# A change to a kernel

A Trainium2 kernel in raw Bass. Each change is traced through the code before it is run; then its result is given, and at the end why.

## The inputs

From the reference program:

~~~python
D_MODEL = 1024
BATCH = 1
SEQ = 1024
DEPTH = 2
DEC_BATCH = 8
DEC_SEQ = 4
PAST_LEN = 8192
PAGE_SIZE = 128
MIX_WIDTH = D_MODEL
MLA_DIM = MIX_WIDTH // 2
RWKV_DIM = MIX_WIDTH // 4
CONV_DIM = MIX_WIDTH - MLA_DIM - RWKV_DIM
MLA_HEADS = 8
MLA_V_DIM = MLA_DIM // MLA_HEADS
MLA_NOPE_DIM = 64
MLA_ROPE_DIM = 32
MLA_Q_RANK = 192
MLA_KV_RANK = 128
ROPE_THETA = 10000.0
ATTN_SCALE = (MLA_NOPE_DIM + MLA_ROPE_DIM) ** -0.5
Q_BLOCK = 128
RWKV_HEAD_DIM = 64
RWKV_HEADS = RWKV_DIM // RWKV_HEAD_DIM
DECAY_LORA = 64
ICLR_LORA = 64
GATE_LORA = 128
GN_EPS = 64e-5
CONV_WIDTH = 3
MLA_PROJ = MLA_Q_RANK + MLA_KV_RANK + MLA_ROPE_DIM
RWKV_PROJ = 3 * RWKV_DIM + DECAY_LORA + ICLR_LORA + GATE_LORA
CONV_PROJ = 3 * CONV_DIM
IN_COLS = MLA_PROJ + RWKV_PROJ + CONV_PROJ
N_GROUPS = 4
EXPERTS_PER_GROUP = 8
N_EXPERTS = N_GROUPS * EXPERTS_PER_GROUP
TOP_K = 2
EXPERT_FF = 256
MOE_BLOCK = 128
ALPHA = (2 * DEPTH) ** 0.25
BETA = (8 * DEPTH) ** -0.25
LN_EPS = 1e-5
RMS_EPS = 1e-6
~~~

The reference program's inputs, by name, type and shape:

~~~text
x_prompt: float32 [1, 1024, 1024]
x_sample: float32 [8, 4, 1024]
cache_ckv: float32 [2, 640, 128, 128]
cache_krope: float32 [2, 640, 128, 32]
state_wkv: float32 [2, 8, 4, 64, 64]
state_shift: float32 [2, 8, 1024]
state_conv: float32 [2, 8, 2, 256]
page_table: int32 [8, 64]
ln_in_g: float32 [1024]
ln_in_b: float32 [1024]
w_in: float32 [2, 1024, 2144]
g_qn: float32 [2, 192]
w_uq: float32 [2, 192, 8, 96]
g_kvn: float32 [2, 128]
w_uk: float32 [2, 128, 8, 64]
w_uv: float32 [2, 128, 8, 64]
mu_shift: float32 [2, 1024]
w0: float32 [2, 256]
w_decay: float32 [2, 64, 256]
a0: float32 [2, 256]
w_iclr: float32 [2, 64, 256]
w_gate_out: float32 [2, 128, 256]
k_k: float32 [2, 256]
k_a: float32 [2, 256]
r_k: float32 [2, 4, 64]
lnx_g: float32 [2, 256]
lnx_b: float32 [2, 256]
conv_w: float32 [2, 3, 256]
w_out: float32 [2, 1024, 1024]
ln1_g: float32 [2, 1024]
ln1_b: float32 [2, 1024]
w_group_router: float32 [2, 1024, 4]
b_group_router: float32 [2, 4]
w_expert_router: float32 [2, 1024, 32]
b_expert_router: float32 [2, 32]
w_exp_gate: float32 [2, 32, 1024, 256]
w_exp_up: float32 [2, 32, 1024, 256]
w_exp_down: float32 [2, 32, 256, 1024]
ln2_g: float32 [2, 1024]
ln2_b: float32 [2, 1024]
~~~

## The kernel

This version passes the check below. Parts that the changes do not touch are left out, as marked.

~~~python
from contextlib import ExitStack
import math
import numpy as np
import concourse.bass as bass
from concourse import mybir
F32 = mybir.dt.float32
I32 = mybir.dt.int32
ACT = mybir.ActivationFunctionType
ALU = mybir.AluOpType
AX = mybir.AxisListType
ds = bass.ds
L, D, P = 2, 1024, 128
SEQ, NB, NT = 1024, 8, 4
NPT = SEQ // P
# ... lines 15 to 18 left out
QR, KR, RR = 192, 128, 32
NH = 8
MLA = QR + KR + RR
# ... lines 22 to 40 left out
LEAD = 2
LAST1, LAST2 = 4, 6
OUT_ORDER = list(range(NPT - 1)) + [NPT, NPT - 1]
C_ID, C_ONES, C_LT = 0, 128, 256
# ... lines 45 to 72 left out
V_END = 24
R_GQ, R_GKV, R_LXG, R_LXB, R_BR = 0, 192, 320, 576, 832
R_END = 868
# ... lines 76 to 83 left out
        same, b16 = r // chunk == q // chunk, r // 16 == q // 16
# ... lines 85 to 128 left out
        self.sem, self.count, self.made = sem, {}, 0
# ... lines 130 to 133 left out
    def at(self, stage, step):
        return self.count[stage, step]
# ... lines 136 to 141 left out
ACT_PROJ = ("n0 n1 n2 h0 n3 h1 n4 h2 n5 h3 n6 h4 n7 F0.8 n8 h5 F0.9 F0.10 F0.11 h6 F0.12 F0.13 h7 M0 M1 M2 M3 h8 "
            + " ".join(f"F1.{f}" for f in range(8, NF)) + " M4 M5 M6 M7 Ft M8 Fs").split()
DVE_PROJ = ("v0 v1 x0 v2 x1 v3 x2 v4 x3 F0.0 F0.1 v5 x4 F0.2 F0.3 v6 x5 F0.4 F0.5 v7 x6 F0.6 F0.7 v8 x7 x8 " + " ".join(f"F1.{f}" for f in range(8)) + " Fs").split()
# ... lines 145 to 166 stand in the diff
DVE_S1 = "sg ssx kk rows".split()
POOL_S1 = "rstd kkn".split()
# ... lines 169 to 261 left out
def build(nc, a, o, scratch):
    with ExitStack() as ctx:
        def sem(name):
            return ctx.enter_context(nc.semaphore(name))
        T = {n: Track(sem(n + "_done")) for n in "pe act dve pool pe_a act_a dve_a pool_a pe_b act_b dve_b pe_s act_s dve_s".split()}
        plan(T)
        pe_m, act_m, dve_m, pool_m, pe_a, act_a, dve_a, pool_a, pe_b, act_b, dve_b, pe_s, act_s, dve_s = T.values()
# ... lines 269 to 281 left out
        def sb(name, shape, dt=F32, scope=ctx):
            return scope.enter_context(nc.sbuf_tensor(name, shape, dt))
        cst = sb("cst", [P, C_END])
        ident, ones = cst[:, C_ID:C_ID + P], cst[:, C_ONES:C_ONES + P]
        vec, vech, omu = sb("vec", [P, V_END]), sb("vech", [P, 6]), sb("omu", [P, 8])
        rows = sb("rows", [P, R_END])
        carry, xss, cvss, shp, cvs = sb("carry", [P, 16]), sb("xss", [P, 8, WS]), sb("cvss", [P, 6, WS]), sb("shp", [P, 8, WS]), sb("cvs", [P, 96])
        gates, m8, den, rden, negm = sb("gates", [P, 2, TILES]), sb("m8", [P, 8]), sb("den", [P, 8]), sb("rden", [P, 8]), sb("negm", [P, 8])
        gn, ss, bon = sb("gn", [P, 16]), sb("ss", [P, 4]), sb("bon", [P, 4])
# ... lines 291 to 307 left out
            tokm = sb("tokm", [P, 8, P], scope=s)
            xs, cvx, rowt = sb("xs", [P, 8, P], scope=s), sb("cvx", [P, 6, P + LEAD], scope=s), sb("rowt", [P, MLA], scope=s)
            cqT, ckvT, cs = sb("cqT", [P, 2, P], scope=s), sb("ckvT", [P, P], scope=s), sb("cs", [P, 64], scope=s)
            th, sg, gate = sb("th", [64, P], scope=s), sb("sg", [P, P], scope=s), sb("gate", [P, 256], scope=s)
# ... lines 312 to 316 left out
            kcat, vrow = sb("kcat", [96, 8, SEQ], scope=s), sb("vrow", [P, NPT, 512], scope=s)
# ... lines 318 to 326 left out
            wlora, wgate = sb("wlora", [P, 256], scope=s), sb("wgate", [P, 256], scope=s)
        with ExitStack() as s:
            w_out = sb("w_out", [P, 8, D], scope=s)
            o_mixT, o_h = ([sb(f"o_{n}{u}", [P, D], scope=s) for u in three] for n in ("mixT", "h"))
# ... lines 331 to 367 left out
        ps = ctx.enter_context(nc.psum_tensor("ps", [P, 4096], F32))
        pA, pB, pC, pD = (ps[:, 1024 * k:1024 * k + 1024] for k in range(4))
        bank = [ps[:, 512 * k:512 * k + 512] for k in range(8)]
        K, Q = bank[:4], bank[4:]
# ... lines 372 to 435 left out
                    sp.wait_ge(pe_a.sem, pe_a.at(before, "mlaT"))
                    sp.wait_ge(act_a.sem, act_a.at(before, "mlaT"))
                    sp.wait_ge(dve_a.sem, dve_a.at(before, "qr"))
# ... lines 439 to 449 left out
                    sp.wait_ge(pe_a.sem, pe_a.at(before, "tokm"))
# ... lines 451 to 536 left out
                sp.wait_ge(pe_b.sem, pe_b.at(("satt", l, NB - 1), "v3"))
# ... lines 538 to 579 left out
                pool.wait_ge(dve_a.sem, dve_a.at(k, "ssx"))
# ... lines 581 to 584 left out
                pool.wait_ge(dve_a.sem, dve_a.at(k, "kkx"))
# ... lines 586 to 589 left out
                pool.wait_ge(dve_a.sem, dve_a.at(k, "hnx"))
# ... lines 591 to 601 left out
                        pool.wait_ge(pe_b.sem, pe_b.at(("satt", l, b - 1), f"v{g}"))
# ... lines 603 to 605 left out
                            pool.wait_ge(dve_b.sem, dve_b.at(("satt", l, b - 1), f"r{g + 2}"))
# ... lines 607 to 706 left out
        def _(pe):
            def tr(out, in_, w=P):
                s = w if isinstance(w, slice) else slice(0, w)
                return pe.transpose(out, in_, ident[s, s])
            def mm(out, lhsT, rhs, start, stop):
                return pe.matmul(out, lhsT, rhs, start=start, stop=stop, skip_group_check=True)
# ... lines 713 to 788 left out
            class Tile:
                def __init__(self, l, i):
                    self.l, self.i, self.k = l, i, ("a", l, i)
                    self.sample = i == NPT
                    self.W = WS if self.sample else P
                    self.w = WS if self.sample else CH
# ... lines 795 to 800 stand in the diff
                    W = self.W
# ... lines 802 to 827 stand in the diff
                    if self.i in (0, NPT):
                        pe.wait_ge(act_a.sem, act_a.at(self.k, "gate"))
                    for f in range(2):
                        m = mm(K[2][:W, 256 + 2 * f:258 + 2 * f], t1[:, f, :W], cst[:, C_HSEL:C_HSEL + 2], True, True)
# ... lines 832 to 838 stand in the diff
                    mm(K[0][:W, 0:256], cqT[:, 0, :W], wuqr[:, 0, :], True, False)
                    self.done(mm(K[0][:W, 0:256], cqT[:, 1, :W], wuqr[:, 1, :], False, True), "q")
                def kkb(self):
                    W = self.W
                    pe.wait_ge(pool_a.sem, pool_a.at(self.k, "kkn"))
                    for h in range(RH):
                        f, s = h // 2, 64 * (h % 2)
# ... lines 846 to 853 stand in the diff
                def V(self):
                    pe.wait_ge(dve_a.sem, dve_a.at(self.k, "kk2"))
                    pe.wait_ge(act_a.sem, act_a.at(self.k, "gate"))
                    self.done(mm(K[2], ckvT[:], wuv[:], True, True), "V")
                def qlat(self):
                    pe.wait_ge(window_in, 48 * (self.l + 1))
                    pe.wait_ge(act_a.sem, act_a.at(self.k, "qn"))
                    pe.wait_ge(dve_a.sem, dve_a.at(self.k, "qn"))
# ... lines 862 to 864 left out
                def qrT(self):
                    W = self.W
                    pe.wait_ge(dve_a.sem, dve_a.at(self.k, "qr"))
                    if self.sample:
                        for h in range(NH):
                            m = tr(K[0][0:32, h * WS:h * WS + W], qr[:W, 32 * h:32 * h + 32], W)
                    else:
                        pe.wait_ge(act_a.sem, act_a.at(self.k, "qn"))
                        pe.wait_ge(dve_a.sem, dve_a.at(self.k, "qn"))
                        for h in range(NH):
                            m = mm(K[3 * (h // 4)][64:96, h % 4 * P:h % 4 * P + P], qr[:, 32 * h:32 * h + 32], ident, True, True)
                    self.done(m, "qrT")
                def new(self):
                    pe.wait_ge(act_a.sem, act_a.at(self.k, "qlat"))
                    pe.wait_ge(dve_a.sem, dve_a.at(self.k, "qrT"))
# ... lines 880 to 884 left out
                def tokm(self):
                    W = self.W
                    pe.wait_ge(dve_a.sem, dve_a.at(self.k, "rkv"))
                    if self.sample:
                        pe.wait_ge(act_a.sem, act_a.at(self.k, "qlat"))
                    else:
                        pe.wait_ge(act_a.sem, act_a.at(self.k, "V"))
                        pe.wait_ge(act_a.sem, act_a.at(self.k, "qrT"))
                    for q, src in enumerate((self.xs[:, 4:6, :], bt, kt, at_)):
                        for f in range(2):
                            m = tr(K23[:W, (2 * q + f) * P:(2 * q + f + 1) * P], src[:, f, :W])
# ... lines 896 to 910 left out
                def gramD(self):
                    if self.sample:
                        pe.wait_ge(dve_a.sem, dve_a.at(self.k, "qrT"))
# ... lines 914 to 919 stand in the diff
                    self.done(self.gram(2, 3), "gram23")
                def gram4(self):
                    pe.wait_ge(dve_a.sem, dve_a.at(self.k, "gram23"))
                    self.done(self.gram(4), "gram4")
                def sq(self, r):
# ... lines 925 to 928 left out
                    else:
                        pe.wait_ge(dve_a.sem, dve_a.at(self.k, "gramD"))
# ... lines 931 to 938 left out
                    pe.wait_ge(dve_a.sem, dve_a.at(self.k, f"rr{r - 1}" if r else "gram4"))
# ... lines 940 to 943 left out
                def off1(self):
# ... lines 945 to 949 left out
                def off2(self):
                    W = self.W
                    pe.wait_ge(act_a.sem, act_a.at(self.k, "off1"))
                    pe.wait_ge(dve_a.sem, dve_a.at(self.k, "off1"))
# ... lines 954 to 956 left out
                def mv(self):
# ... lines 958 to 964 left out
                def off3(self):
                    W = self.W
                    pe.wait_ge(act_a.sem, act_a.at(self.k, "off2"))
                    pe.wait_ge(dve_a.sem, dve_a.at(self.k, "off2"))
                    self.done(self.times(K[0], gXT, gR), "off3")
                def wt(self):
                    W = self.W
                    pe.wait_ge(dve_a.sem, dve_a.at(self.k, "off3"))
                    pe.wait_ge(act_a.sem, act_a.at(self.k, "mv"))
# ... lines 974 to 981 left out
                    pe.wait_ge(act_a.sem, act_a.at(self.k, "wt"))
                    pe.wait_ge(dve_a.sem, dve_a.at(self.k, "wt"))
                    if c:
                        pe.wait_ge(dve_a.sem, dve_a.at(self.k, "st0"))
# ... lines 986 to 1003 left out
                    pe.wait_ge(act_a.sem, act_a.at(self.k, "wt"))
# ... lines 1005 to 1019 left out
                def y_sample(self):
                    pe.wait_ge(dve_a.sem, dve_a.at(self.k, "u0"))
# ... lines 1022 to 1027 left out
                def st_sample(self):
                    pe.wait_ge(dve_a.sem, dve_a.at(self.k, "um"))
                    self.done(self.state_part(2, um, False), "st0")
# ... lines 1031 to 1036 stand in the diff
                    self.done(m, "mixT")
            class Att:
                def __init__(self, l, i):
                    self.l, self.i, self.k, self.nk = l, i, ("att", l, i), i + 1
                def done(self, m, step):
                    m.then_inc(pe_b.sem, pe_b.mark(self.k, step))
                def s(self, h):
                    keys = self.nk * P
                    if h == 0:
                        pe.wait_ge(act_a.sem, act_a.at(("a", self.l, self.i), "kn"))
                        pe.wait_ge(dve_a.sem, dve_a.at(("a", self.l, self.i), "kn"))
                        pe.wait_ge(act_a.sem, act_a.at(("a", self.l, self.i), "qrT"))
                    if self.nk > 4 and h:
                        pe.wait_ge(dve_b.sem, dve_b.at(self.k, f"s{h - 1}"))
                    elif h >= 2:
                        pe.wait_ge(dve_b.sem, dve_b.at(self.k, f"s{h - 2}"))
                    for at in range(0, keys, 512):
# ... lines 1054 to 1057 left out
                def pt(self, h, half):
                    if half and self.nk <= 4:
                        return
                    if half:
                        pe.wait_ge(act_b.sem, act_b.at(self.k, f"pt{h}.0"))
                    else:
                        pe.wait_ge(act_b.sem, act_b.at(self.k, f"p{h}"))
                        if h:
                            pe.wait_ge(act_b.sem, act_b.at(self.k, f"pt{h - 1}.{int(self.nk > 4)}"))
                    for k in range(4 * half, min(self.nk, 4 * half + 4)):
                        m = tr(Q[2][:, k % 4 * P:k % 4 * P + P], S_sb[h % 2][:, k * P:k * P + P])
                    self.done(m, f"pt{h}.{half}")
                def pv(self, p):
                    if p == 0:
                        pe.wait_ge(dve_b.sem, dve_b.at(("satt", self.l, self.i), "o3"))
# ... lines 1073 to 1084 left out
            class Sample:
# ... lines 1086 to 1088 left out
                def done(self, m, step):
                    m.then_inc(pe_b.sem, pe_b.mark(self.k, step))
# ... lines 1091 to 1122 left out
                def v(self, g):
                    out = Q[3][:, 256:384]
                    pe.wait_ge(dve_b.sem, dve_b.at(self.k, f"T{g}"))
                    if g:
                        pe.wait_ge(dve_b.sem, dve_b.at(self.k, f"o{g - 1}"))
                    for v in range(16):
                        r = slice(32 * (v % 4), 32 * (v % 4) + 32)
                        m = mm(out[r], pST[g % 2][:, 32 * v:32 * v + 32], ckvr[g][:, v, :], v < 4, v >= (12 if g else 13))
                    if g == 0:
                        m = mm(out[0:32], pnT[:], kvRs[:], False, True)
                    self.done(m, f"v{g}")
            class Nothing:
                def lora(self):
# ... lines 1136 to 1148 stand in the diff
                x.lora()
                x.mlaT()
# ... lines 1151 to 1197 left out
            def end_of_slot(x, y, b):
# ... lines 1199 to 1216 left out
                x.st(1)
                b.scores(7)
# ... lines 1219 to 1233 stand in the diff
                t.pv(0)
                t.pt(2, 0)
                x.qrT()
                t.pt(2, 1)
# ... lines 1238 to 1245 stand in the diff
                t.pt(4, 0)
                x.sq(0)
# ... lines 1248 to 1309 left out
            def last_slot(l, w, t):
                k = ("sfin", l)
                out = Output(l)
                def done(m, step):
                    m.then_inc(pe_s.sem, pe_s.mark(k, step))
                t.s(0)
                t.s(1)
                pe.wait_ge(dve_b.sem, dve_b.at(("satt", l, NB - 1), "o3"))
# ... lines 1318 to 1347 left out
                rank, chosen, before = Q[0], r_t[4], flat(r_sum)
# ... lines 1349 to 1435 left out
        def _(act):
            def cp(out, in_):
                return act.activation(out, in_, ACT.Copy)
            def load_x(l, t):
                src = a["x"] if l == 0 else xd
# ... lines 1441 to 1451 left out
            def transposed_rows(l, t):
                act.wait_ge(pe_m.sem, pe_m.at(("proj", l), f"h{t}"))
                src = ps[:, 1024 * (t % 2):1024 * (t % 2) + 1024].rearrange("p (k t) -> p k t", k=8)
# ... lines 1455 to 1525 left out
            class Tile:
                def __init__(self, l, i):
                    self.l, self.i, self.k = l, i, ("a", l, i)
                    self.sample = i == NPT
                    self.W = WS if self.sample else P
# ... lines 1531 to 1537 stand in the diff
                    W = self.W
# ... lines 1539 to 1547 left out
                    self.done(act.activation(sg[:, :W], self.xs[:, 7, :W], ACT.Tanh, scale=0.5), "th")
# ... lines 1549 to 1582 stand in the diff
                    act.wait_ge(dve_a.sem, dve_a.at(self.k, "logs"))
# ... lines 1584 to 1586 left out
                def qn(self):
                    W = self.W
                    act.wait_ge(pe_a.sem, pe_a.at(self.k, "q"))
                    dst = qcat[1] if self.sample else qcat[self.i % 2]
                    self.done(cp(dst[0:64].rearrange("p (h two) t -> p h two t", two=2)[:, :, 0, :W], v3(K[3], 4)[0:64, :, :W]), "qn")
                def kn(self):
                    act.wait_ge(pe_a.sem, pe_a.at(self.k, "kn"))
                    at = self.i * P
                    self.done(cp(kcat[0:64].rearrange("p (h two) t -> p h two t", two=2)[:, :, 0, at:at + P], v3(K[1], 4)[0:64]), "kn")
                def V(self):
                    act.wait_ge(pe_a.sem, pe_a.at(self.k, "V"))
                    self.done(cp(vrow[:, self.i, :], K[2]), "V")
                def qlat(self):
                    act.wait_ge(pe_a.sem, pe_a.at(self.k, "qlat"))
                    src = K[3][:, 0:NH * WS].rearrange("p (h b t) -> p b h t", h=NH, b=NB)
                    self.done(cp(qcurs[:].rearrange("p b (h t) -> p b h t", h=NH), src), "qlat")
                def qrT(self):
                    act.wait_ge(pe_a.sem, pe_a.at(self.k, "qrT"))
                    q = qcat[self.i % 2]
                    cp(q[64:96, 0:4, :], v3(K[0], 4)[64:96])
                    self.done(cp(q[64:96, 4:8, :], v3(K[3], 4)[64:96]), "qrT")
# ... lines 1608 to 1613 stand in the diff
                    act.wait_ge(pe_a.sem, pe_a.at(self.k, f"sq{r}"))
                    self.done(cp((gX if r % 2 == 0 else gD)[:W, :, :self.w], v3(K[0], 4)[:W, :, :self.w]), f"sq{r}")
                def off1(self):
                    W = self.W
                    act.wait_ge(pe_a.sem, pe_a.at(self.k, "off1"))
                    self.done(cp(gD[:W, :, :self.w], v3(K[0], 4)[:W, :, :self.w]), "off1")
                def mv(self):
                    W = self.W
                    act.wait_ge(pe_a.sem, pe_a.at(self.k, "mv"))
                    cp(bon[:W], K[1][:W, 256:260])
                    self.done(cp(mv[:W], K[1][:W, 0:256]), "mv")
                def off2(self):
                    W = self.W
                    act.wait_ge(pe_a.sem, pe_a.at(self.k, "off2"))
                    self.done(cp(gXT[:W, :, :self.w], v3(K[2], 4)[:W, :, :self.w]), "off2")
                def wt(self):
                    W = self.W
                    act.wait_ge(pe_a.sem, pe_a.at(self.k, "wt"))
# ... lines 1632 to 1636 left out
                def mixT(self):
                    W = self.W
                    act.wait_ge(pe_a.sem, pe_a.at(self.k, "mixT"))
                    act.wait_ge(mixC_out, 16 * self.n)
                    self.done(cp(mixC[:, 0:2, :W], v3(Q[2] if self.sample else K[1][:, 256:512], 2)[:, :, :W]), "mixT")
            class Att:
                def __init__(self, l, i):
                    self.l, self.i, self.k, self.nk = l, i, ("att", l, i), i + 1
                def done(self, m, step):
                    m.then_inc(act_b.sem, act_b.mark(self.k, step))
                def p(self, h):
                    keys = self.nk * P
                    act.wait_ge(dve_b.sem, dve_b.at(self.k, f"s{h}"))
                    self.done(act.activation(S_sb[h % 2][:, :keys], S_sb[h % 2][:, :keys], ACT.Exp, bias=negm[:, h:h + 1], scale=SCALE,
                                             accum_out=den[:, h:h + 1]), f"p{h}")
                def pt(self, h, half):
                    if half and self.nk <= 4:
                        return
                    n = min(self.nk - 4 * half, 4)
                    act.wait_ge(pe_b.sem, pe_b.at(self.k, f"pt{h}.{half}"))
                    self.done(cp(PT[:, h % 2, 4 * half:4 * half + n, :], v3(Q[2], n)), f"pt{h}.{half}")
# ... lines 1658 to 1660 left out
            class Sample:
                def __init__(self, l, b):
                    self.l, self.b, self.k = l, b, ("satt", l, b)
                def done(self, m, step):
                    m.then_inc(act_b.sem, act_b.mark(self.k, step))
# ... lines 1666 to 1668 left out
                def exp(self, g):
                    b, p = self.b, pS[g % 2]
                    act.wait_ge(dve_b.sem, dve_b.at(self.k, f"m{g}"))
                    act.activation(p, p, ACT.Exp, bias=sneg[:, g:g + 1], scale=SCALE, accum_out=sdg[:, g:g + 1] if g else sden[:, b:b + 1])
                    if g:
                        m = act.activation(fade[:, g:g + 1], sneg[:, g - 1:g], ACT.Exp, bias=sneg[:, g:g + 1], scale=-1.0)
                    else:
                        m = act.activation(pn[:], sns[:, b, :], ACT.Exp, bias=sneg[0:32, 0:1], scale=SCALE, accum_out=sdn[:, b:b + 1])
                    self.done(m, f"e{g}")
            class Nothing:
                def th(self):
                    pass
                def ssq(self):
                    pass
                def lora(self):
                    pass
                def mlaT(self):
# ... lines 1686 to 1695 stand in the diff
                x.ssq()
# ... lines 1697 to 1713 left out
            def first_slot(l):
# ... lines 1715 to 1726 left out
                x.sq(1)
# ... lines 1728 to 1745 stand in the diff
                x.qrT()
                t.pt(2, 1)
# ... lines 1748 to 1753 stand in the diff
                x.sq(0)
# ... lines 1755 to 1767 left out
            def end_of_slot(x, y, b):
# ... lines 1769 to 1774 stand in the diff
                b.keys(4)
# ... lines 1776 to 1784 left out
                b.keys(11)
# ... lines 1786 to 1792 stand in the diff
            class Output:
# ... lines 1794 to 1893 left out
        def _(dve):
# ... lines 1895 to 1936 left out
            def shift_feature(l, g, f):
                n = g * NF + f
                src, dst = bank[4 + n % 2], stage[n % 4]
# ... lines 1940 to 1986 left out
            class Tile:
# ... lines 1988 to 1995 left out
                def done(self, m, step):
                    m.then_inc(dve_a.sem, dve_a.mark(self.k, step))
                def pf(self, col, nf):
                    return bc(vec[:, col:col + nf], [P, nf, self.W])
                def sg(self):
                    W = self.W
                    dve.wait_ge(act_a.sem, act_a.at(self.k, "th"))
                    self.done(dve.tensor_scalar(sg[:, :W], sg[:, :W], 0.5, 0.5, ALU.mult, ALU.add), "sg")
                def kk(self):
                    W = self.W
                    tt(kk[:, :, :W], self.xs[:, 2:4, :W], self.pf(V_KK, 2), ALU.mult)
                    dve.drain()
                    self.done(tt(t1[:, :, :W], kk[:, :, :W], kk[:, :, :W], ALU.mult), "kk")
                def ssx(self):
                    W = self.W
                    dve.wait_ge(act_a.sem, act_a.at(self.k, "ssq"))
                    self.done(dve.tensor_scalar(ss[:W, 2:4], ss[:W, 0:2], 1e-6, None, ALU.add), "ssx")
                def rows(self):
                    W = self.W
                    tt(tmpr[:W, 0:32], rowt[:W, 320:352], cs[:W, 0:32], ALU.mult)
                    tt(tmpr[:W, 32:48], rowt[:W, 336:352], cs[:W, 32:48], ALU.mult)
                    tt(tmpr[:W, 48:64], rowt[:W, 320:336], cs[:W, 48:64], ALU.mult)
                    dve.drain()
                    tt(rowt[:W, 320:352], tmpr[:W, 0:32], tmpr[:W, 32:64], ALU.add)
                    dve.wait_ge(pool_a.sem, pool_a.at(self.k, "rstd"))
                    dve.scalar_tensor_tensor(rowt[:W, 0:QR], rowt[:W, 0:QR], ss[:W, 2:3], rows[:W, R_GQ:R_GQ + QR], ALU.mult, ALU.mult)
                    self.done(dve.scalar_tensor_tensor(rowt[:W, QR:QR + KR], rowt[:W, QR:QR + KR], ss[:W, 3:4], rows[:W, R_GKV:R_GKV + KR],
                                                       ALU.mult, ALU.mult), "rows")
                def kkx(self):
                    W = self.W
                    dve.wait_ge(pe_a.sem, pe_a.at(self.k, "kks"))
                    if self.sample:
                        dve.memset(qrbd[:], 0.0)
                        dve.drain()
# ... lines 2030 to 2038 stand in the diff
                            dve.tensor_tensor_scan(l1[:, f, :W], cst[:, C_SEG4:C_SEG4 + WS], lw[:, f, :W], 0.0, ALU.mult, ALU.add)
                    else:
                        dve.tensor_tensor_scan(flat(l1), cst[:, C_SEG:C_SEG + 2 * P], flat(lw), 0.0, ALU.mult, ALU.add)
                    dve.drain()
                    self.done(tt(l0[:, :, :W], l1[:, :, :W], lw[:, :, :W], ALU.subtract), "logs")
                def qn(self):
                    W = self.W
                    dve.wait_ge(pe_a.sem, pe_a.at(self.k, "q"))
                    dst = qcat[1] if self.sample else qcat[self.i % 2]
                    self.done(dve.tensor_copy(dst[0:64].rearrange("p (h two) t -> p h two t", two=2)[:, :, 1, :W], v3(K[3], 4)[64:128, :, :W]), "qn")
                def qr(self):
# ... lines 2050 to 2058 left out
                def kk2(self):
                    W = self.W
                    dve.wait_ge(pe_a.sem, pe_a.at(self.k, "kkb"))
                    self.done(tt(kk[:, :, :W], kk[:, :, :W], v3(K[2][:, 256:512], 2)[:, :, :W], ALU.mult), "kk2")
                def rkv(self):
# ... lines 2064 to 2067 left out
                    dve.wait_ge(act_a.sem, act_a.at(self.k, "exps"))
# ... lines 2069 to 2081 left out
                def kn(self):
                    dve.wait_ge(pe_a.sem, pe_a.at(self.k, "kn"))
                    at = self.i * P
                    self.done(dve.tensor_copy(kcat[0:64].rearrange("p (h two) t -> p h two t", two=2)[:, :, 1, at:at + P], v3(K[1], 4)[64:128]), "kn")
                def qrT(self):
                    dve.wait_ge(pe_a.sem, pe_a.at(self.k, "qrT"))
                    src = K[0][0:32, 0:NH * WS].rearrange("p (h b t) -> p b h t", h=NH, b=NB)
# ... lines 2089 to 2109 left out
                def gramD(self):
                    W = self.W
                    dve.wait_ge(pe_a.sem, pe_a.at(self.k, "gramD"))
# ... lines 2113 to 2118 left out
                def gram23(self):
                    dve.wait_ge(pe_a.sem, pe_a.at(self.k, "gram23"))
                    self.done(self.masked((gM, 2, 3), (gB, 3, 4)), "gram23")
                def gram4(self):
                    dve.wait_ge(pe_a.sem, pe_a.at(self.k, "gram4"))
# ... lines 2124 to 2133 left out
                def off1(self):
                    W = self.W
                    dve.wait_ge(pe_a.sem, pe_a.at(self.k, "off1"))
                    self.done(dve.tensor_copy(gDT[:W, :, :self.w], v3(K[1], 4)[:W, :, :self.w]), "off1")
                def off2(self):
                    W = self.W
                    dve.wait_ge(pe_a.sem, pe_a.at(self.k, "off2"))
# ... lines 2141 to 2144 left out
                    dve.wait_ge(pe_a.sem, pe_a.at(self.k, "off3"))
# ... lines 2146 to 2148 left out
                    dve.wait_ge(pe_a.sem, pe_a.at(self.k, "wt"))
                    self.done(dve.tensor_copy(u2[:W], K[3][:W, 0:256]), "wt")
# ... lines 2151 to 2156 left out
                    dve.wait_ge(pe_a.sem, pe_a.at(self.k, "u0"))
# ... lines 2158 to 2189 left out
                    dve.wait_ge(pe_a.sem, pe_a.at(self.k, "st0"))
# ... lines 2191 to 2232 left out
                def y(self):
                    W = self.W
                    y2 = yt[:W]
                    dve.tensor_copy(y2, K[0][:W, 128:384])
                    dve.drain()
                    ypairs = y2.rearrange("p (f a v) -> p a f v", f=2, a=2)
                    self.done(tt(ypairs, ypairs, by_pair(K23, 64)[:W], ALU.add), "y")
# ... lines 2240 to 2254 left out
                    self.done(dve.tensor_scalar(gn[:W, 8:12], gn[:W, 12:16], 1 / 64, 64e-5, ALU.mult, ALU.add), "hnx")
                def yn(self):
# ... lines 2257 to 2268 left out
                    dve.wait_ge(act_a.sem, act_a.at(self.k, "gate"))
                    self.done(tt(mix[:W], y2, (gate_s if self.sample else gate)[:W], ALU.mult), "yn")
            class Att:
                def __init__(self, l, i):
                    self.l, self.i, self.k, self.nk = l, i, ("att", l, i), i + 1
                def s(self, h):
# ... lines 2275 to 2278 left out
                    src = ps[:, 2048:2048 + keys] if self.nk > 4 else Q[h % 2][:, :keys]
# ... lines 2280 to 2289 left out
            class Sample:
# ... lines 2291 to 2297 left out
                        dve.wait_ge(pe_b.sem, pe_b.at(("satt", self.l, self.b - 1), f"s{g + 2}"))
# ... lines 2299 to 2320 left out
                def turned(self, g):
# ... lines 2322 to 2328 left out
                    dve.transpose(pST[g % 2], pS[g % 2]).then_inc(dve_b.sem, dve_b.mark(self.k, f"T{g}"))
                def o(self, g):
# ... lines 2331 to 2340 left out
                    m.then_inc(dve_b.sem, dve_b.mark(self.k, f"o{g}"))
            class Nothing:
                def sg(self):
                    pass
                def ssx(self):
                    pass
                def kk(self):
# ... lines 2348 to 2359 stand in the diff
                x.sg()
# ... lines 2361 to 2418 left out
                end_of_slot(x, z, b)
# ... lines 2420 to 2429 stand in the diff
                b.s(1)
# ... lines 2431 to 2440 left out
                b.o(1)
# ... lines 2442 to 2466 stand in the diff
                x.sq(0)
# ... lines 2468 to 2569 left out
                def done(m, step):
                    m.then_inc(dve_s.sem, dve_s.mark(k, step))
# ... lines 2572 to 2590 left out
                dve.wait_ge(pe_s.sem, pe_s.at(k, "wT"))
# ... lines 2592 to 2654 left out
                dve.scalar_tensor_tensor(rowA[:], own, float(SKIP), t_c, ALU.mult, ALU.add).then_inc(dve_m.sem, dve_m.mark(k_, "rows"))
# ... lines 2656 to 2808 left out
~~~

## The check

Each version is built for the chip and then run in the instruction-level simulator with its race detector on. The run must end, and the outputs must be finite and agree with the reference within bounds. A version can fail by a data race, a semaphore race, a deadlock, NaN or inf, wrong values, a read of memory that it has not written, or a refusal by the build. The simulator fills memory that was never written with NaN and refuses most reads of bytes that still belong to an earlier tile.

## Change 1, to the kernel above

~~~diff
--- before.py
+++ after.py
@@ -145,22 +145,22 @@
 PE_SATT = "k0 k1 k2 k3 k4 k5 s0 k6 k7 k8 k9 s1 v0 k10 k11 k12 k13 s2 v1 k14 k15 s3 v2 v3".split()
 ACT_SATT = "k0 k1 k2 k3 k4 k5 k6 k7 e0 k8 k9 k10 k11 e1 k12 k13 k14 k15 e2 e3".split()
 DVE_SATT = "r0 r1 s0 m0 T0 r2 s1 m1 r3 o0 T1 s2 m2 o1 T2 s3 m3 o2 T3 o3".split()
-PE_A = ("kn V qrT tokm gramD gram23 sq0 gram4 rr0 sq1 rr1 sq2 rr2 off1 off2 mv off3 wt "
+PE_A = ("gramD gram23 sq0 gram4 rr0 sq1 rr1 sq2 rr2 off1 off2 mv off3 wt "
         "u0 st0 u1 st1").split()
 PE_S = ("q kkb qlat qrT tokm gramD gram23 new sq0 gram4 rr0 sq1 rr1 sq2 rr2 off1 off2 mv off3 wt").split()
 PE_S0 = ("1u0 2mlaT 2lora 2kks 1y2 1st0 2q 2kkb 2kn 1mixT 2V 2qrT 2tokm 2gramD 2gram23 2sq0 2gram4 2rr0 2sq1 2rr1 2sq2 2rr2 2off1 2off2 2mv 2off3 2wt "
          "2u0 2st0 2u1 2st1").split()
-ACT_A = "kn V qrT tokm sq0 sq1 sq2 off1 off2 mv wt".split()
+ACT_A = "sq0 sq1 sq2 off1".split()
 ACT_S = "exps qn qlat tokm sq0".split()
-ACT_S0 = "2ssq 1sq1 2th 1sq2 1off1 1off2 1mv 1wt 2lora 2gate 2mlaT 2exps 2qn 2kn 1mixT 2V 2qrT 2tokm 2sq0 2sq1 2sq2 2off1 2off2 2mv 2wt".split()
-DVE_A = ("kk2 rkv kn gramD gram23 sq0 gram4 rr0 sq1 rr1 sq2 rr2 off1 off2 off3 wt u0 st0 conv u1 st1").split()
+ACT_S0 = "2ssq 1sq1 2th 1sq2 1off1 1off2 1mv 1wt 2lora 2gate 2mlaT 2exps 2qn 2kn 1mixT 2V 2qrT 2tokm 2sq0 2sq1 2sq2 2off1".split()
+DVE_A = "gramD gram23 sq0 gram4 rr0 sq1 rr1 sq2 rr2 off1".split()
 DVE_S = ("kkx logs qn qr kk2 rkv qrT gramD gram23 new sq0 gram4 rr0").split()
 DVE_S0 = ("2ssx 1sq1 1rr1 2sg 2kk 1sq2 1rr2 1off1 1off2 1off3 1wt 2rows 1vm 1u0 1um 2kkx 2logs 1y 1st0 1hnx 1conv 1yn 2qn 2qr 2kk2 2rkv 2kn 2gramD 2gram23 2sq0 "
-          "2gram4 2rr0 2sq1 2rr1 2sq2 2rr2 2off1 2off2 2off3 2wt 2u0 2st0 2conv 2u1 2st1").split()
+          "2gram4 2rr0 2sq1 2rr1 2sq2 2rr2 2off1").split()
 POOL_S0 = "2rstd 2kkn 1hn".split()
-PE_SEAM = "2lora 2mlaT 2kks 2q 2kkb 1mixT".split()
-ACT_SEAM = "2th 2ssq 2lora 2mlaT 2exps 2qn 1mixT 2gate".split()
-DVE_SEAM = "1y 2sg 2ssx 2kk 2rows 2kkx 2logs 1hnx 2qn 2qr 1yn".split()
+PE_SEAM = "2lora 2mlaT 2gate 2kks 2q 2kkb 2kn 2V 2qrT 2tokm 1mixT".split()
+ACT_SEAM = "2th 2ssq 1off2 1mv 1wt 2lora 2cq 2mlaT 2qn 2exps 2kn 2gate 2V 2qrT 2tokm 1mixT".split()
+DVE_SEAM = ("1off2 2sg 2ssx 2kk 1off3 2rows 1wt 1u0 1st0 1conv 1u1 1st1 1y 2kkx 2logs 2qn 2qr 1hnx 2kk2 2kn 2rkv 1yn").split()
 POOL_SEAM = "2rstd 2kkn 1hn".split()
 PE_S1 = "lora mlaT kks".split()
 ACT_S1 = "th ssq lora gate mlaT".split()
@@ -795,6 +795,7 @@
                     self.chunks = [slice(0, WS)] if self.sample else [slice(0, CH), slice(CH, P)]
                     self.xs = xss if self.sample else xs
                     self.n = l * NPT + i
+                    self.seam = 0 < i < NPT
                 def done(self, m, step):
                     m.then_inc(pe_a.sem, pe_a.mark(self.k, step))
                 def lora(self):
@@ -802,26 +803,38 @@
                     if self.sample:
                         pe.wait_ge(w_mix_in, 96 * (self.l + 1))
                     pe.wait_ge(act_a.sem, act_a.at(self.k, "th"))
-                    pe.wait_ge(dve_a.sem, dve_a.at(self.k, "sg"))
                     if self.i == 0:
                         pe.wait_ge(act_a.sem, act_a.at(("a", self.l, NPT), "wt"))
                         pe.wait_ge(dve_a.sem, dve_a.at(("a", self.l, NPT), "wt"))
-                    elif not self.sample:
+                    elif self.seam:
+                        pe.wait_ge(act_b.sem, act_b.at(("satt", self.l, self.i - 1), "k14"))
+                    decay, iclr = (Q[1][:, 0:256], Q[1][:, 256:512]) if self.seam else (K[1], K[3])
+                    for f in range(2):
+                        mm(decay[:, f * P:f * P + W], wlora[0:64, f * P:f * P + P], th[:, :W], True, True)
+                        m = mm(iclr[:, f * P:f * P + W], wlora[64:128, f * P:f * P + P], self.xs[64:128, 6, :W], True, True)
+                    if self.seam:
+                        self.done(m, "lora")
+                    else:
+                        self.gate("lora")
+                def gate(self, step="gate"):
+                    W = self.W
+                    pe.wait_ge(dve_a.sem, dve_a.at(self.k, "sg"))
+                    if self.seam:
                         pe.wait_ge(dve_a.sem, dve_a.at(("a", self.l, self.i - 1), "y"))
-                    for f in range(2):
-                        mm(K[1][:, f * P:f * P + W], wlora[0:64, f * P:f * P + P], th[:, :W], True, True)
-                        mm(K[3][:, f * P:f * P + W], wlora[64:128, f * P:f * P + P], self.xs[64:128, 6, :W], True, True)
-                    self.done(mm(K[2][:W, 0:256], sg[:, :W], wgate[:], True, True), "lora")
+                    self.done(mm(K[2][:W, 0:256], sg[:, :W], wgate[:], True, True), step)
                 def mlaT(self):
                     W = self.W
+                    out = Q[2] if self.seam else K[0]
                     pe.wait_ge(dve_a.sem, dve_a.at(self.k, "rows"))
                     if self.i == 0:
                         pe.wait_ge(act_a.sem, act_a.at(("a", self.l, NPT), "wt"))
-                    tr(K[0][:, 0:W], rowt[:W, 0:128], W)
-                    tr(K[0][0:64, P:P + W], rowt[:W, 128:192], W)
-                    tr(K[0][:, 2 * P:2 * P + W], rowt[:W, 192:320], W)
+                    elif self.seam:
+                        pe.wait_ge(act_b.sem, act_b.at(("satt", self.l, self.i - 1), "k15"))
+                    tr(out[:, 0:W], rowt[:W, 0:128], W)
+                    tr(out[0:64, P:P + W], rowt[:W, 128:192], W)
+                    tr(out[:, 2 * P:2 * P + W], rowt[:W, 192:320], W)
                     at = 0 if self.sample else 64
-                    self.done(mm(K[0][at:at + 32, 3 * P:3 * P + W], rowt[:W, 320:352], ident[:W, :W], True, True), "mlaT")
+                    self.done(mm(out[at:at + 32, 3 * P:3 * P + W], rowt[:W, 320:352], ident[:W, :W], True, True), "mlaT")
                 def kks(self):
                     W = self.W
                     pe.wait_ge(dve_a.sem, dve_a.at(self.k, "kk"))
@@ -832,7 +845,7 @@
                     self.done(m, "kks")
                 def q(self):
                     W = self.W
-                    pe.wait_ge(act_a.sem, act_a.at(self.k, "mlaT"))
+                    pe.wait_ge(act_a.sem, act_a.at(self.k, "cq" if self.seam else "mlaT"))
                     for h in range(4):
                         mm(K[3][:, h * P:h * P + W], wuqn[:, 0, h * P:h * P + P], cqT[:, 0, :W], True, False)
                         mm(K[3][:, h * P:h * P + W], wuqn[:, 1, h * P:h * P + P], cqT[:, 1, :W], False, True)
@@ -846,8 +859,7 @@
                         m = mm(K[2][s:s + 64, 256 + f * P:256 + f * P + W], gn[:W, h:h + 1].to_broadcast([W, 64]), ident[:W, :W], True, True)
                     self.done(m, "kkb")
                 def kn(self):
-                    if self.i:
-                        pe.wait_ge(act_a.sem, act_a.at(("a", self.l, self.i - 1), "mixT"))
+                    pe.wait_ge(act_a.sem, act_a.at(self.k, "mlaT"))
                     for h in range(4):
                         m = mm(K[1][:, h * P:h * P + P], wuk[:, h * P:h * P + P], ckvT[:], True, True)
                     self.done(m, "kn")
@@ -914,6 +926,8 @@
                     else:
                         pe.wait_ge(act_a.sem, act_a.at(self.k, "kn"))
                         pe.wait_ge(dve_a.sem, dve_a.at(self.k, "kn"))
+                    if self.seam:
+                        pe.wait_ge(act_a.sem, act_a.at(("a", self.l, self.i - 1), "mixT"))
                     self.done(self.gram(0, 1), "gramD")
                 def gram23(self):
                     pe.wait_ge(act_a.sem, act_a.at(self.k, "tokm"))
@@ -1031,6 +1045,9 @@
                 def mixT(self):
                     W = self.W
                     pe.wait_ge(dve_a.sem, dve_a.at(self.k, "yn"))
+                    if self.i + 1 < NPT:
+                        pe.wait_ge(act_a.sem, act_a.at(("a", self.l, self.i + 1), "kn"))
+                        pe.wait_ge(dve_a.sem, dve_a.at(("a", self.l, self.i + 1), "kn"))
                     out = Q[2] if self.sample else K[1][:, 256:512]
                     for f in range(2):
                         m = tr(out[:, f * P:f * P + W], mix[:W, f * P:f * P + P], W)
@@ -1136,13 +1153,19 @@
                     pass
                 def mlaT(self):
                     pass
+                def gate(self):
+                    pass
                 def kks(self):
                     pass
+                def q(self):
+                    pass
             def seam(y, b):
-                b.v(2)
                 y.lora()
                 y.mlaT()
+                b.v(2)
+                y.gate()
                 y.kks()
+                y.q()
                 b.v(3)
             def sample_tile(l):
                 x = Tile(l, NPT)
@@ -1219,15 +1242,13 @@
                 seam(y, b)
             def slot(w, x, y, t, b):
                 t.s(0)
+                x.kkb()
                 t.s(1)
-                x.q()
+                x.kn()
                 t.pt(0, 0)
                 t.pt(0, 1)
                 t.s(2)
-                x.kkb()
                 t.pt(1, 0)
-                w.mixT()
-                x.kn()
                 t.pt(1, 1)
                 t.s(3)
                 x.V()
@@ -1238,8 +1259,9 @@
                 t.s(4)
                 x.tokm()
                 t.pt(3, 0)
+                w.mixT()
+                t.pt(3, 1)
                 x.gramD()
-                t.pt(3, 1)
                 t.s(5)
                 x.gram23()
                 t.pv(1)
@@ -1531,7 +1553,7 @@
                     self.w = WS if self.sample else CH
                     self.xs = xss if self.sample else xs
                     self.n = l * TILES + (0 if self.sample else i + 1)
-                    self.before = ("a", l, i - 1 if i else NPT)
+                    self.seam = 0 < i < NPT
                 def done(self, m, step):
                     m.then_inc(act_a.sem, act_a.mark(self.k, step))
                 def th(self):
@@ -1549,34 +1571,39 @@
                 def ssq(self):
                     W = self.W
                     act.wait_ge(row_in, 32 * (self.n + 1))
-                    if 0 < self.i < NPT:
-                        act.wait_ge(pe_a.sem, pe_a.at(self.before, "st1"))
-                    act.activation(mv[:W, 0:QR], rowt[:W, 0:QR], ACT.Square, scale=QR ** -0.5, accum_out=ss[:W, 0:1])
-                    self.done(act.activation(wT[:W, 0:KR], rowt[:W, QR:QR + KR], ACT.Square, scale=KR ** -0.5, accum_out=ss[:W, 1:2]), "ssq")
+                    if self.seam:
+                        act.wait_ge(pe_a.sem, pe_a.at(("a", self.l, self.i - 1), "qrT"))
+                    square = (qr, tmpr) if self.seam else (mv, wT)
+                    act.activation(square[0][:W, 0:QR], rowt[:W, 0:QR], ACT.Square, scale=QR ** -0.5, accum_out=ss[:W, 0:1])
+                    self.done(act.activation(square[1][:W, 0:KR], rowt[:W, QR:QR + KR], ACT.Square, scale=KR ** -0.5, accum_out=ss[:W, 1:2]), "ssq")
                 def lora(self):
                     W = self.W
                     act.wait_ge(pe_a.sem, pe_a.at(self.k, "lora"))
+                    decay, iclr = (Q[1][:, 0:256], Q[1][:, 256:512]) if self.seam else (K[1], K[3])
                     for f in range(2):
-                        act.activation(lw[:, f, :W], K[1][:, f * P:f * P + W], ACT.Tanh, bias=vech[:, f:f + 1], scale=0.5)
-                        m = act.activation(ta[:, f, :W], K[3][:, f * P:f * P + W], ACT.Tanh, bias=vech[:, 2 + f:3 + f], scale=0.5)
+                        act.activation(lw[:, f, :W], decay[:, f * P:f * P + W], ACT.Tanh, bias=vech[:, f:f + 1], scale=0.5)
+                        m = act.activation(ta[:, f, :W], iclr[:, f * P:f * P + W], ACT.Tanh, bias=vech[:, 2 + f:3 + f], scale=0.5)
                     self.done(m, "lora")
                 def gate(self):
                     W = self.W
-                    if 0 < self.i < NPT:
+                    if self.seam:
                         act.wait_ge(dve_a.sem, dve_a.at(self.k, "kk2"))
                     self.done(cp((gate_s if self.sample else gate)[:W], K[2][:W, 0:256]), "gate")
                 def mlaT(self):
                     W = self.W
                     act.wait_ge(pe_a.sem, pe_a.at(self.k, "mlaT"))
-                    cp(cqT[:, 0, :W], K[0][:, 0:W])
-                    cp(cqT[0:64, 1, :W], K[0][0:64, P:P + W])
+                    src = Q[2] if self.seam else K[0]
+                    cp(cqT[:, 0, :W], src[:, 0:W])
+                    m = cp(cqT[0:64, 1, :W], src[0:64, P:P + W])
+                    if self.seam:
+                        self.done(m, "cq")
                     if self.sample:
                         cp(kvTs[:], K[0][:, 2 * P:2 * P + W])
                         cp(krTs[:], K[0][0:32, 3 * P:3 * P + W])
                         m = cp(kvRs[:], rowt[:W, QR:QR + KR])
                     else:
-                        cp(ckvT[:], K[0][:, 2 * P:3 * P])
-                        m = cp(kcat[64:96, :, self.i * P:self.i * P + P], K[0][64:96, 3 * P:4 * P].unsqueeze(1).to_broadcast([32, 8, P]))
+                        cp(ckvT[:], src[:, 2 * P:3 * P])
+                        m = cp(kcat[64:96, :, self.i * P:self.i * P + P], src[64:96, 3 * P:4 * P].unsqueeze(1).to_broadcast([32, 8, P]))
                     self.done(m, "mlaT")
                 def exps(self):
                     W = self.W
@@ -1608,6 +1635,8 @@
                 def tokm(self):
                     W = self.W
                     act.wait_ge(pe_a.sem, pe_a.at(self.k, "tokm"))
+                    if self.seam:
+                        act.wait_ge(dve_a.sem, dve_a.at(("a", self.l, self.i - 1), "yn"))
                     self.done(cp(tokm[:W], v3(K23, 8)[:W]), "tokm")
                 def sq(self, r):
                     W = self.W
@@ -1686,10 +1715,9 @@
                     pass
             def seam(y, b):
                 b.exp(2)
-                y.ssq()
-                b.exp(3)
                 y.lora()
                 y.mlaT()
+                b.exp(3)
             def sample_tile(l):
                 x = Tile(l, NPT)
                 x.th()
@@ -1728,18 +1756,17 @@
                 x.sq(2)
                 end_of_slot(x, z, b)
             def slot(w, x, y, t, b):
+                x.qn()
                 t.p(0)
                 x.exps()
                 t.p(1)
                 t.pt(0, 0)
-                x.qn()
+                x.kn()
                 t.pt(0, 1)
                 t.p(2)
                 t.pt(1, 0)
-                w.mixT()
+                t.pt(1, 1)
                 x.gate()
-                x.kn()
-                t.pt(1, 1)
                 t.p(3)
                 x.V()
                 t.pt(2, 0)
@@ -1748,6 +1775,7 @@
                 t.p(4)
                 x.tokm()
                 t.pt(3, 0)
+                w.mixT()
                 t.pt(3, 1)
                 t.p(5)
                 t.pt(4, 0)
@@ -1769,6 +1797,8 @@
                 b.keys(0)
                 b.keys(1)
                 x.off1()
+                y.th()
+                y.ssq()
                 b.keys(2)
                 b.keys(3)
                 x.off2()
@@ -1786,7 +1816,6 @@
                 b.exp(1)
                 b.keys(12)
                 b.keys(13)
-                y.th()
                 b.keys(14)
                 b.keys(15)
                 seam(y, b)
@@ -2030,9 +2059,15 @@
                     self.done(dve.tensor_scalar(gn[:W, 0:4], K[2][:W, 256:260], 1e-24, None, ALU.max), "kkx")
                 def logs(self):
                     W = self.W
+                    self.logs_scaled()
+                    self.logs_summed()
+                def logs_scaled(self):
+                    W = self.W
                     dve.wait_ge(act_a.sem, act_a.at(self.k, "lora"))
                     dve.tensor_scalar(lw[:, :, :W], lw[:, :, :W], DECAY, DECAY, ALU.mult, ALU.add)
                     dve.tensor_scalar(ta[:, :, :W], ta[:, :, :W], 0.5, 0.5, ALU.mult, ALU.add)
+                def logs_summed(self):
+                    W = self.W
                     dve.drain()
                     if self.sample:
                         for f in range(2):
@@ -2348,12 +2383,15 @@
                     pass
                 def rows(self):
                     pass
+                def kkx(self):
+                    pass
+                def logs_scaled(self):
+                    pass
             def seam(y, b):
-                y.ssx()
-                y.kk()
                 b.o(2)
+                y.kkx()
                 b.turned(3)
-                y.rows()
+                y.logs_scaled()
                 b.o(3)
             def sample_tile(l):
                 x = Tile(l, NPT)
@@ -2420,10 +2458,14 @@
             def end_of_slot(x, y, b):
                 x.off1()
                 x.off2()
+                y.sg()
+                y.ssx()
+                y.kk()
                 b.s(0)
                 b.max(0)
                 x.off3()
                 b.turned(0)
+                y.rows()
                 x.wt()
                 b.ropes(2)
                 x.conv_first()
@@ -2442,25 +2484,23 @@
                 b.turned(2)
                 x.st(1)
                 b.s(3)
+                x.y()
                 b.max(3)
-                x.y()
-                y.sg()
                 seam(y, b)
             def slot(w, x, y, t, b):
                 t.s(0)
-                x.kkx()
-                x.logs()
+                x.logs_summed()
                 t.s(1)
-                w.hnx()
                 x.qn()
                 x.qr()
                 t.s(2)
-                w.yn()
+                w.hnx()
                 x.kk2()
-                x.rkv()
                 x.kn()
                 t.s(3)
+                x.rkv()
                 t.s(4)
+                w.yn()
                 x.gramD()
                 t.s(5)
                 x.gram23()
~~~

### Trace

1. Hunks in order.
- Plan strings: steps move between PE_A/ACT_A/DVE_A and the SEAM lists, with new marks `gate` (PE) and `cq` (ACT).
- PE Tile: `self.seam`. `lora` goes to Q[1] (bank 5) after `k14`, and `mlaT` to Q[2] (bank 6) after `k15`. `gate` is split off into K[2].
- PE `q` waits `cq`; `kn` waits own `mlaT`; `gramD` waits `mixT` of i-1; `mixT` waits `kn` of i+1.
- PE Nothing, seam and slot are reordered, with `w.mixT()` late.
- ACT Tile: `ssq` squares into `qr`, `tmpr`. `lora`/`mlaT` read Q[1]/Q[2]. `tokm` waits `yn` of i-1.
- ACT seam, slot and end_of_slot are reordered, with `th` and `ssq` early.
- DVE: `logs` is split in two. `ssx kk rows` move into end_of_slot and `sg` moves earlier in it, `kkx` and `logs_scaled` into the seam. `w.hnx` and `w.yn` move later in the slot.

2. Do the marks match the issue order? DVE issues off1, off2, y.sg, y.ssx, y.kk, off3, y.rows, wt, ..., st(1), x.y, then kkx, logs_summed, qn, qr, w.hnx, kk2, kn, rkv, w.yn. DVE_SEAM reads the same. ACT issues qn, exps, kn, gate, V, qrT, tokm, w.mixT, as ACT_SEAM has it. PE issues lora, mlaT, gate, kks, q, kkb, kn, V, qrT, tokm, w.mixT, then gramD, which matches. How `plan` treats the last tile is left out.

3. Are new method calls present on Nothing? PE gains `gate` and `q`, DVE gains `kkx` and `logs_scaled`, and ACT's `th ssq lora mlaT` were there. All calls resolve.

4. Q[1] lifetime: PE `lora` writes it, and ACT `lora` reads it. The next writer is `t.s(1)`, or `t.s(0)` when nk > 4. PE `q` has by then waited `cq`, which ACT marks after its `lora` reads. ACT is strict FIFO by the Trainium skill's PSUM page, so the reads are done. Q[2]: `pt(0,0)` waits `p0`, which ACT issues after `mlaT`. What sample keys and scores leave in banks 5 and 6 before the seam is in lines left out; `k14` and `k15` are the waits on show.

5. K banks: `gate` waits `y` of i-1 before writing K[2], and `q` (K[3], K[0]) and `kn` (K[1]) follow it on PE. DVE `y` comes after `st(1)`, so the K readers of the previous tile are finished. K[1] is then shared by `kn` and `mixT`: `mixT` waits both `kn` copies of i+1, and `gramD` waits ACT `mixT`. `kks` and `kkb` share K[2]: `kkb` waits `kkn`, which waits `kkx`, and so follows the DVE read. These orders hold in PSUM.

6. `ssq` scratch: `qr` and `tmpr` are free once PE `qrT` of i-1 has run, since it waited DVE `qr`. DVE `rows` writes `tmpr` later, after `ssx` waited ACT `ssq`. The width of `tmpr`, and whether `conv` uses it, are left out.

7. Early `y.rows` waits Pool `rstd`, and `y.sg` waits ACT `th`, whose loads depend on SP. The Pool and SP queue orders are left out. In the printed part `rstd` needs only `ssx`, already issued. No cycle is visible.

8. The late `w.yn`: what does it read that tile x overwrites? It ends with `tt(mix[:W], y2, (gate_s if self.sample else gate)[:W], ALU.mult)`. The ACT `tokm` copy received a new wait on `yn` of i-1, so `tokm` is guarded. Another shared operand is `gate`, declared once: `gate = ... sb("gate", [P, 256], scope=s)`. Its writer is `cp((gate_s if self.sample else gate)[:W], K[2][:W, 0:256])`, preceded for seam tiles by `act.wait_ge(dve_a.sem, dve_a.at(self.k, "kk2"))`. Before the change DVE issued `w.yn()` and then `x.kk2()`, so the `kk2` wait also covered the read of the old gate. Now DVE issues `x.kk2()`, `x.kn()`, `t.s(3)`, `x.rkv()`, `t.s(4)`, `w.yn()`. The `kk2` wait no longer protects it.

9. Is this an unordered pair, or fixed in the wrong order? Take w = tile 0, x = tile 1, t = attention of tile 0.
- ACT writes `gate` for tile 1 in `x.gate()`, before `t.p(3)`.
- PE `x.V()` waits `act_a.at(self.k, "gate")`, i.e. tile 1's gate copy, and stands before `t.s(4)` in PE's slot.
- DVE `t.s(4)` reads the scores of head 4 from PSUM (`src = ... Q[h % 2]`), so it needs PE's `t.s(4)`; its wait line is left out.
- DVE issues `w.yn()` after that.

So the chain is gate(1) written, then V, then PE s4, then DVE s4, then yn(0) reads `gate`. The write always precedes the read, and the semaphores order the two. The wait in `yn` on tile 0's `gate` mark is met long before and brings nothing back.

10. A middle trip, w = tile 3 and x = tile 4: nk = 4, scores in Q[0], and the same chain holds. The last such trip has w = tile 6 and x = tile 7: nk = 7, scores in banks 4 and 5, again the same. Tile 7 has no following prompt tile to overwrite its gate, and the sample tile uses `gate_s`. Tiles 0 to 6 in both layers multiply the normalised RWKV output by the gate of the next 128 tokens. All values are finite and written.

11. Could an earlier read save it? `hnx` and the left-out part of `yn` precede the gate multiply, but the multiply itself reads `gate` directly and is issued after `t.s(4)`. No printed line copies `gate` elsewhere.

12. The late `hnx`: `gn[:W, 8:12]` and `12:16` do not meet `gn[:W, 0:4]`, which `kkx` and `kkb` use. `mix` is read by `mixT` of w, and the next `yn` is a slot later. Neither place adds a fault on the printed lines.

13. Weighing: the certain fault on every schedule is the stale-order read of `gate` in step 9. It is ordered through PE `V` and the scores of head 4, so a race report on that pair is unlikely. Left-out lines (`tmpr` width and use, SP and Pool order, bank use of the sample keys) carry some risk of an earlier failure. The forecast is that the run ends with finite outputs, and that the mixed RWKV rows of seven of the eight prompt tiles are gated by the wrong tile and miss the bounds.

Verdict before the run: it gives wrong values (chance of passing: 4 in 100).

### Result

The version failed with a data race.

~~~text
PsumBankConflict: PSUM bank conflict (core 0): PE WRITE(ps) and the earlier PE WRITE(ps) both use PSUM bank 5, partitions 0-31, and nothing orders them: the earlier instruction is PE instruction #1027 and engine PE is only synchronized with PE instructions through #997. PSUM collision: two Tensor Engine matmuls from different row tiles (stationary operands at SBUF partitions 0 and 64, tiling mode 64x128) write the same PSUM bank quadrant (partitions 0-127 and 0-127) without ordering. The PE array runs different row tiles of one tiling mode concurrently; on trn2 this is NRT error 1004 (PSUM_COLLISION) at 4 or more fp32 columns per matmul and silently wrong sums at 1-2 columns.
Prior Instruction I-4015 :  PE Matmult wait:S[act_b_done]>=17 out=[dt.float32@ps_set+2560:[[4096, 128], [1, 128]]] in=[dt.float32@th_set:[[128, 64], [1, 128]], dt.float32@wlora_set:[[256, 64], [1, 128]]] start_tensor_calc=True stop_tensor_calc=True tile_size=(64, 128) tile_position=(0, 0) 
Current Instruction I-4016 :  PE Matmult out=[dt.float32@ps_set+2816:[[4096, 128], [1, 128]]] in=[dt.float32@xs_set+66304:[[1024, 64], [1, 128]], dt.float32@wlora_set+16384:[[256, 64], [1, 128]]] start_tensor_calc=True stop_tensor_calc=True tile_size=(64, 128) tile_position=(64, 0) 
~~~

## Trying a fix

The message names two PE matmuls: I-4015 takes stationary `wlora` from partition 0, I-4016 from partition 64. Their outputs start at `ps` columns 2560 and 2816, so both lie in bank 5 (2560 to 3071). The changed line that sets `decay` and `iclr` to the two halves of `Q[1]` put them there; before, they used `K[1]` and `K[3]`. Queue order does not separate row tiles. A repair must order both decay matmuls before both iclr matmuls. A wait on PE's own count does so, without claiming a bank whose use is left out. Tiles with `K[1]` and `K[3]` need none. Step 9's `gate` overwrite also stands: `w.yn` must precede `x.kk2`, whose mark releases the copy.

~~~diff
--- before.py
+++ after.py
@@ -159,7 +159,7 @@
           "2gram4 2rr0 2sq1 2rr1 2sq2 2rr2 2off1").split()
 POOL_S0 = "2rstd 2kkn 1hn".split()
-PE_SEAM = "2lora 2mlaT 2gate 2kks 2q 2kkb 2kn 2V 2qrT 2tokm 1mixT".split()
+PE_SEAM = "2decay 2lora 2mlaT 2gate 2kks 2q 2kkb 2kn 2V 2qrT 2tokm 1mixT".split()
 ACT_SEAM = "2th 2ssq 1off2 1mv 1wt 2lora 2cq 2mlaT 2qn 2exps 2kn 2gate 2V 2qrT 2tokm 1mixT".split()
-DVE_SEAM = ("1off2 2sg 2ssx 2kk 1off3 2rows 1wt 1u0 1st0 1conv 1u1 1st1 1y 2kkx 2logs 2qn 2qr 1hnx 2kk2 2kn 2rkv 1yn").split()
+DVE_SEAM = ("1off2 2sg 2ssx 2kk 1off3 2rows 1wt 1u0 1st0 1conv 1u1 1st1 1y 2kkx 2logs 2qn 2qr 1hnx 1yn 2kk2 2kn 2rkv").split()
 POOL_SEAM = "2rstd 2kkn 1hn".split()
 PE_S1 = "lora mlaT kks".split()
@@ -811,5 +811,9 @@
                     decay, iclr = (Q[1][:, 0:256], Q[1][:, 256:512]) if self.seam else (K[1], K[3])
                     for f in range(2):
-                        mm(decay[:, f * P:f * P + W], wlora[0:64, f * P:f * P + P], th[:, :W], True, True)
+                        m = mm(decay[:, f * P:f * P + W], wlora[0:64, f * P:f * P + P], th[:, :W], True, True)
+                    if self.seam:
+                        self.done(m, "decay")
+                        pe.wait_ge(pe_a.sem, pe_a.at(self.k, "decay"))
+                    for f in range(2):
                         m = mm(iclr[:, f * P:f * P + W], wlora[64:128, f * P:f * P + P], self.xs[64:128, 6, :W], True, True)
                     if self.seam:
@@ -2496,4 +2500,5 @@
                 t.s(2)
                 w.hnx()
+                w.yn()
                 x.kk2()
                 x.kn()
@@ -2501,5 +2506,4 @@
                 x.rkv()
                 t.s(4)
-                w.yn()
                 x.gramD()
                 t.s(5)
~~~

The wait makes PE complete both decay matmuls before an iclr matmul enters bank 5, and `kk2` again covers the old gate's last read. The new mark stands first in `PE_SEAM`, matching issue order; `yn` moves in both list and slot. Left-out lines leave risk: how `plan` drops steps for the last tile, what PE `mv` reads while the early `kk` writes `t1`, and the width of `tmpr`. An earlier race could have hidden one of these, though most printed orders hold. Chance of passing: 66 in 100.

The patched version passed the check.

The run confirms that the patched version builds, meets no race and matches the reference; it was not run on a chip. The wait removes the reported race; the early `w.yn()` removes the gate fault by the printed code, though no run has shown that fault. The text before the patch said that a repair must order both decay matmuls before both iclr matmuls. That was too strict: the other order, or two different banks, would also keep the row tiles apart. The patch gives up the overlap of decay and iclr matmuls in seam tiles and the late place of `w.yn()`. Neither the early `yn` nor the wait was tested alone. The forecast's doubts about `plan`, `mv` and `tmpr` were guesses at left-out lines, and the check found no fault there.

## Why change 1 failed

Different row tiles of one tiling mode may not write one PSUM bank × quadrant at once: the message and the Trainium skill's PSUM page both say so. Disjoint columns do not help, for the two outputs that the message names start 256 columns apart and are 128 wide. Before the change the same adjacent matmuls wrote `K[1]` and `K[3]`, banks 1 and 3, which protected them without a wait.

A chip would be harmed too: each matmul writes 128 fp32 columns, above the 4 at which the page gives error 1004 (not run on a chip).

The trace in hindsight. Step 4 stopped short. Step 1 had noted "`lora` goes to Q[1] (bank 5)", but step 4 asked only who used the bank before and after, and never set the two matmuls inside the loop against each other. Step 5 looked only at the K banks, and step 13, which took the gate for the first fault and forecast a run that ends with finite outputs, left this unseen.

The second fault, steps 8 to 11, stands by the printed code. The failing run stopped at the race, so the effect of the stale-order read was not run.

To carry over. When a change moves two matmul outputs into one PSUM bank, compare the start partitions of their stationary operands; if those give different row tiles of one tiling mode, neither disjoint columns nor PE queue order makes the shared bank quadrant safe. A wait on the first matmul's completion does, and so do separate banks.
